# One transformer layer with windowed attention, gated linear attention and routed experts

A Trainium2 kernel in Tile, and a series of changes to it. Each change is traced through the code, then its result is given.

The kernel runs one layer over 1024 tokens: windowed attention, gated linear attention, sixteen experts that take 128 tokens each, a per-layer embedding gate and a final norm. Most matrix products on PE split each float32 operand into a high and a low float32r part and sum three matmuls, with the splits made on ScalarE and VectorE or GpSimd. Weights pass in pieces through SBUF pools such as `wraw`, `rawA` and `rawC`, and `cycle` picks the pool for each expert piece, while PSUM banks come from four tags with two slots each. DRAM tiles such as `h_d` and `pw_d` carry rows between phases, and the experts add their results to `h_d` by indirect DMA. Tracked data dependencies and slot releases order the work, and `on_pe` can also tie PE instructions to the order of the code.

## The inputs

The reference program's inputs, by name, type and shape:

~~~text
x: float32 [1, 1024, 1024]
p: float32 [1, 1, 1024, 256]
positions: int32 [1, 1024]
norm_mix: float32 [1, 1024]
w_in: float32 [1, 1024, 5920]
gla_gate_up_fwd: float32 [1, 16, 512]
gla_gate_bias_fwd: float32 [1, 512]
gla_gate_up_bwd: float32 [1, 16, 512]
gla_gate_bias_bwd: float32 [1, 512]
attn_sink: float32 [1, 8]
gla_norm: float32 [1, 1024]
w_branch_attn: float32 [1, 512, 1024]
w_branch_gla: float32 [1, 1024, 1024]
w_out: float32 [1, 1024, 1024]
norm_ffn: float32 [1, 1024]
w_router: float32 [1, 1024, 16]
w_exp_gate: float32 [1, 16, 1024, 1024]
w_exp_up: float32 [1, 16, 1024, 1024]
w_exp_down: float32 [1, 16, 1024, 1024]
norm_ple: float32 [1, 1024]
w_ple_gate: float32 [1, 1024, 1024]
w_ple: float32 [1, 256, 1024]
norm_final: float32 [1024]
~~~

## The kernel

This version passes the check below. Parts that the changes do not touch are left out, as marked.

~~~python
import math
from contextlib import ExitStack, contextmanager
from functools import partial
import concourse.bass as bass
import concourse.tile as tile
from concourse import mybir
from concourse._compat import with_exitstack
F32 = mybir.dt.float32
F32R = mybir.dt.float32r
BF16 = mybir.dt.bfloat16
I32 = mybir.dt.int32
U8 = mybir.dt.uint8
AF = mybir.ActivationFunctionType
ALU = mybir.AluOpType
PSUM = bass.MemoryType.PSUM
DRAM = bass.MemoryType.DRAM
X = mybir.AxisListType.X
T = 1024
NT = 8
D = 1024
KC = 8
EPS = 1e-6
NE = 16
INV_FREQ = [float(500000.0 ** (-i / 8.0)) for i in range(8)]
C_QA, C_KA, C_QG, C_KG, C_VG, C_RG, C_Z, C_GA, C_GG = 0, 512, 768, 1280, 1792, 2816, 3840, 3872, 4896
EDGE_SMALL = 24
SIZE = {F32: 4, F32R: 4, I32: 4, BF16: 2, U8: 1}
class Lines:
    def __init__(self, pool, behind=0):
        self.pool, self.behind = pool, behind
    def tile(self, shape, dt, behind=0, **kw):
        n = math.prod(shape[1:])
        if self.behind:
            at = behind // SIZE[dt]
            t = self.pool.tile([shape[0], n + self.behind // SIZE[dt]], dt, **kw)[:, at:at + n]
            return self.shaped(t, shape)
        per = 128 // SIZE[dt]
        if n % per == 0:
            return self.pool.tile(shape, dt, **kw)
        return self.shaped(self.pool.tile([shape[0], -(-n // per) * per], dt, **kw)[:, 0:n], shape)
    def shaped(self, t, shape):
        if len(shape) == 2:
            return t
        names = "abc"[:len(shape) - 1]
        return t.rearrange(f"p ({' '.join(names)}) -> p {' '.join(names)}", **dict(zip(names, shape[1:])))
@contextmanager
def lines(pool, behind=0):
    with pool as p:
        yield Lines(p, behind)
# ... lines 50 to 56 left out
):
# ... lines 58 to 64 left out
    def pool(name, bufs=1, side=None, space=None, behind=0):
        kw = {}
        if side:
            kw["side"] = side
        if space is not None:
            kw["space"] = space
        if space != DRAM:
            kw["reuse_waits"] = "tile"
        made = tc.tile_pool(name=name, bufs=bufs, **kw)
        return made if space is not None or name == "small" else lines(made, behind)
    ctx.enter_context(tc.tile_pool(name="edge", bufs=1, side="right")).tile([128, 24], F32, name="edge")
    const = ctx.enter_context(pool("const"))
    small = ctx.enter_context(pool("small", bufs=3))
    ctx.enter_context(tc.tile_pool(name="edge_small", bufs=1)).tile([128, EDGE_SMALL], F32, name="edge_small")
# ... lines 79 to 81 left out
    BUFS = {"mm": 2, "tr": 2, "a": 2, "b": 2}
    def bank(tag="mm"):
        return ps.tile([128, 512], F32, tag=tag, name="ps_" + tag, bufs=BUFS[tag])
    def bcast_row(ap1d, n):
        return bass.AP(tensor=ap1d.tensor, offset=ap1d.offset, ap=[[0, 128], [1, n]])
    in_order, behind = [False], [None]
    def on_pe(ins):
        if in_order[0]:
            if behind[0] is not None:
                tc.add_manual_dep(ins.ins, behind[0].name,
                                  mybir.DependencyInfo(mybir.DependencyClass.NoSync, mybir.DependencyReason.DATA),
                                  reason="program order")
            behind[0] = ins.ins
        return ins
    def matmul(*args, **kw):
        return on_pe(nc.tensor.matmul(*args, **kw))
    def turn(*args):
        return on_pe(nc.tensor.transpose(*args))
    def split(hi, lo, src, eng=nc.vector):
        return nc.scalar.copy(hi, src), eng.tensor_sub(lo, src, hi)
    def mm3(out_ps, sh, sl, mh, ml, start, stop):
        matmul(out_ps, sh, mh, start=start, stop=False)
        matmul(out_ps, sh, ml, start=False, stop=False)
        matmul(out_ps, sl, mh, start=False, stop=stop)
    def rstd_of(ssum, n, n_col=1, sp=None, eng=nc.vector):
        sp = sp or small
        shape = [128, n_col]
        v = sp.tile(shape, F32, name=f"rs_v{n_col}")
        eng.tensor_scalar(v, ssum, 1.0 / n, EPS, op0=ALU.mult, op1=ALU.add)
        y = sp.tile(shape, F32, name=f"rs_y{n_col}")
        t = sp.tile(shape, F32, name=f"rs_t{n_col}")
# ... lines 113 to 126 left out
    ident = const.tile([128, 128], F32, name="ident")
# ... lines 128 to 130 left out
    warm = const.tile([128, 1], F32, name="warm")
# ... lines 132 to 135 left out
    aT_h = aT_pool.tile([128, KC, T], F32R, name="aT_h")
    aT_l = aT_pool.tile([128, KC, T], F32R, name="aT_l")
    sinkb = const.tile([128, 8], F32, name="sinkb")
    cols = const.tile([128, 40], F32, name="cols")
    gnorm, nfcol, plcol, posc = cols[:, 0:8], cols[:, 16:24], cols[:, 24:32], cols[:, 32:40]
    bmask = const.tile([128, 128], U8, name="bmask")
    tri = const.tile([128, 128], BF16, name="tri")
    ones = const.tile([128, 128], BF16, name="ones")
    def small_constants(tmpc):
        gst = tmpc.tile([32, 128], F32, name="gst")
        for r, v in ((0, gla_norm), (8, bias_f), (12, bias_b), (16, norm_ffn), (24, norm_ple)):
            nc.scalar.dma_start(gst[r:r + v.shape[0] // 128], v.rearrange("(c p) -> c p", p=128))
        posi = tmpc.tile([8, 128], I32, name="posi")
        nc.scalar.dma_start(posi, positions.rearrange("(c p) -> c p", p=128))
        nc.scalar.dma_start(sinkb, bcast_row(sink, 8))
        posf = tmpc.tile([8, 128], F32, name="posf")
# ... lines 152 to 156 left out
        jp = tmpc.tile([128, 128], I32, name="jp")
# ... lines 158 to 162 left out
    cosT = const.tile([128, 8, 8], F32, name="cosT")
    sinT = const.tile([128, 8, 8], F32, name="sinT")
    iot = const.tile([128, 128], BF16, name="iot")
    nc.gpsimd.iota(iot, pattern=[[1, 128]], base=1, channel_multiplier=0, allow_small_or_imprecise_dtypes=True)
    tok = const.tile([128, NT, 2], BF16, name="tok")
    nc.gpsimd.iota(tok[:, :, 0], pattern=[[128, NT]], base=0, channel_multiplier=0, allow_small_or_imprecise_dtypes=True)
    nc.gpsimd.iota(tok[:, :, 1], pattern=[[0, NT]], base=0, channel_multiplier=1, allow_small_or_imprecise_dtypes=True)
    posT = const.tile([128, NT, NE], BF16, name="posT")
    TOK = 192
    whl = ctx.enter_context(pool("whl", bufs=4, behind=256))
    def piece(loads, kc=KC, n=256, hl=None, cuts=1, eng=nc.vector, behind=0):
        raw = wraw.tile([128, kc, n], F32, tag="raw", name="raw")
        h, l = [(hl or whl).tile([128, kc, n], F32R, tag=x if hl else "hi", name=x, behind=behind)
                for x in ("wh", "wl")]
        for i in range(cuts):
            ks = slice(i * kc // cuts, (i + 1) * kc // cuts)
            for c0, ap in loads:
                nc.sync.dma_start(raw[:, ks, c0:c0 + ap.shape[1]], ap.rearrange("(c p) n -> p c n", p=128)[:, ks])
        for i in range(cuts):
            ks = slice(i * kc // cuts, (i + 1) * kc // cuts)
            split(h[:, ks], l[:, ks], raw[:, ks], eng[i] if type(eng) is tuple else eng)
        return h, l
    def proj_tok(ps_ap, w, t, c0, n):
        tt = slice(t * 128, (t + 1) * 128)
        for k in range(KC):
            mm3(ps_ap, aT_h[:, k, tt], aT_l[:, k, tt], w[0][:, k, c0:c0 + n], w[1][:, k, c0:c0 + n],
                k == 0, k == KC - 1)
    def proj_T(ps_ap, w, half, c0, src=None, nk=KC):
        sh, sl = src or (aT_h, aT_l)
        tt = slice(half * 512, half * 512 + 512)
        for k in range(nk):
            mm3(ps_ap, w[0][:, k, c0:c0 + 128], w[1][:, k, c0:c0 + 128], sh[:, k, tt], sl[:, k, tt],
                k == 0, k == nk - 1)
    sZ = ExitStack()
    zp = sZ.enter_context(pool("zp"))
    em = zp.tile([128, 4, 2, 8], F32, name="em")
    sg_d = dram.tile([2, D, T], F32, name="sg_d")
    m1_d = dram.tile([D, T], F32, name="m1_d")
    oT_d = dram.tile([D, T], F32, name="oT_d")
    b_d = dram.tile([4, 4, 128, 512], F32, name="b_d")
    def gate_piece(g, q):
        base = (C_GA, C_GG)[g]
        return piece([(0, w_in[:, base + q * 256: base + (q + 1) * 256])])
# ... lines 206 to 223 left out
    new_sg = lambda: gp.tile([128, 2, 512], F32, tag="sgr", name="sgr", bufs=2)
    kT_h = atA.tile([128, 2, T], F32R, name="kT_h", bufs=1)
    kT_l = atA.tile([128, T], F32R, name="kT_l", bufs=1)
    va = atA.tile([128, NT, 128], F32, name="va", bufs=1)
    identb = atA.tile([128, 128], BF16, name="identb", bufs=1)
    nc.vector.tensor_copy(identb, ident)
    amask = atA.tile([128, 2, 128], BF16, name="amask", bufs=1)
# ... lines 231 to 235 left out
    nsink = atA.tile([128, 8], F32, name="nsink", bufs=1)
    def rope(dst, t, nh, pre):
# ... lines 238 to 241 left out
        tm = [atA.tile([128, nh, 8], F32, name=f"{pre}{i}", bufs=1) for i in range(4)]
# ... lines 243 to 248 left out
    def kv_tile(t):
        pq = bank("mm")
        proj_tok(pq[:, 0:256], w_kv, t, 0, 256)
        nc.vector.tensor_copy(va[:, t], pq[:, 128:256])
        kt = atA.tile([128, 128], F32, name="kt", bufs=1)
        nc.scalar.copy(kt, pq[:, 0:128])
        rope(kt, t, 2, "rk")
        return kt
    def k_turned(t, kt):
        pt = bank("a")
        tt = slice(t * 128, (t + 1) * 128)
        turn(pt[:, 0:128], kt, ident)
        for g in range(2):
            r, o = [slice(i * 64, i * 64 + 64) for i in (g, 1 - g)]
            nc.scalar.copy(kT_h[r, g, tt], pt[r, 0:128])
            nc.gpsimd.tensor_copy(kT_h[o, g, tt], kT_h[r, g, tt])
            nc.vector.tensor_sub(kT_l[r, tt], pt[r, 0:128], kT_h[r, g, tt])
    qts, qT, w_q = [], {}, []
    def q_proj(t):
        qt = qtp.tile([128, 512], F32, name="qt")
        pq = bank("b")
        for g in range(2):
            proj_tok(pq[:, g * 256:(g + 1) * 256], w_q[g], t, 0, 256)
        nc.scalar.copy(qt.rearrange("p (c g d) -> p g c d", g=2, d=64),
                       pq.rearrange("p (g c d) -> p g c d", g=2, d=64))
        rope(qt, t, 8, "rq")
        qts.append(qt)
    with pool("wqp", behind=256) as wqp, pool("pro", bufs=2) as pro, pool("pro1") as pro1:
        nmix = gp.tile([128, D], F32, tag="sgr", name="nmix", bufs=2)
        ss = pro1.tile([128, NT], F32, name="ssx")
        xts = []
        def load_x(t):
            xt = pro.tile([128, D], F32, name="xt", bufs=4)
            nc.sync.dma_start(xt, x[t * 128:(t + 1) * 128])
            xts.append(xt)
# ... lines 284 to 292 left out
        def norm_tile(t):
            if t + 4 < NT:
                load_x(t + 4)
            if t in (0, 1, 2, 4, 6):
                grp = range(t, t + (2 if t > 1 else 1))
                for u in grp:
                    junk = pro.tile([128, D], F32, name="a")
# ... lines 300 to 303 left out
            a = pro.tile([128, D], F32, name="a")
            if t:
                nc.vector.scalar_tensor_tensor(a, xts[t], rs[t], nmix, op0=ALU.mult, op1=ALU.mult)
            else:
                for cs, eng in ((slice(0, 512), nc.vector), (slice(512, D), nc.gpsimd)):
                    eng.tensor_mul(a[:, cs], xts[t][:, cs], nmix[:, cs])
                diag = pro1.tile([128, 128], F32, name="diag")
# ... lines 311 to 321 left out
        def rotary():
            invf = pro1.tile([128, 8], F32, name="invf")
            for i in range(8):
                nc.vector.memset(invf[:, i:i + 1], INV_FREQ[i])
            ang = pro1.tile([128, 8, 8], F32, name="ang")
            nrd = pro1.tile([128, 8, 8], F32, name="nrd")
            nc.vector.tensor_tensor(ang, posc.unsqueeze(2).to_broadcast([128, 8, 8]),
                                    invf.unsqueeze(1).to_broadcast([128, 8, 8]), op=ALU.mult)
            MAGIC = 12582912.0
# ... lines 331 to 354 left out
    zT = zu.tile([128, T], F32R, name="zT")
    U = zu.tile([128, 2, 512], F32R, name="U")
    def z_proj():
        with pool("zw") as zw:
            wz = zw.tile([128, KC, 32], F32, name="wz")
            nc.scalar.dma_start(wz, w_in[:, C_Z:C_Z + 32].rearrange("(c p) n -> p c n", p=128))
            wzp = zw.tile([128, KC, 64], F32R, name="wzp")
            split(wzp[:, :, 0:32], wzp[:, :, 32:64], wz)
            nc.gpsimd.memset(zT[96:128].bitcast(F32), 1.0)
            for half in range(2):
# ... lines 365 to 372 left out
                z2 = zw.tile([32, 512], F32, name="z2", bufs=2)
                nc.scalar.copy(z2, pz[32:64])
                z = zw.tile([32, 512], F32, name="z", bufs=2)
# ... lines 376 to 379 left out
            U0 = zw.tile([128, 2, 512], F32, name="U0")
# ... lines 381 to 387 left out
            ul = zw.tile([128, 2, 512], F32, name="ul")
            nc.vector.tensor_sub(ul, U0, U)
            pidx = zw.tile([128, 1], I32, name="pidx")
            nc.gpsimd.iota(pidx, pattern=[[0, 1]], base=0, channel_multiplier=1)
            lowm = zw.tile([128, 1], F32, name="lowm")
            nc.vector.tensor_scalar(lowm, pidx, 97.0, None, op0=ALU.is_equal)
            him = zw.tile([128, 1], F32, name="him")
# ... lines 395 to 401 left out
    with pool("lp") as lp:
        one = lp.tile([128, 128], F32, name="one")
        nc.gpsimd.memset(one, 1.0)
        for h in range(4):
            if h in (1, 3):
                gate_proj(0, h // 2 + 1, new_sg)
            lt = lp.tile([128, 4, 512], F32, name="lt", bufs=2)
            lm = lp.tile([128, 4, 512], F32, name="lm", bufs=2)
# ... lines 410 to 418 left out
            mid = small.tile([128, 4, 2, 2], F32, name="mid")
# ... lines 420 to 436 left out
    def q_tile(t):
        pt = bank("tr")
        for c in range(4):
            turn(pt[:, c * 128:(c + 1) * 128], qts[t][:, c * 128:(c + 1) * 128], ident)
        qhl = ap2.tile([128, 2, 4, 128], F32R, name="qT")
        pt = pt.rearrange("p (c t) -> p c t", c=4)
        for g in range(2):
            r, o = [slice(i * 64, i * 64 + 64) for i in (g, 1 - g)]
            nc.scalar.copy(qhl[r, g], pt[r])
            nc.vector.tensor_sub(qhl[o, g], pt[r], qhl[r, g])
        qT[t] = qhl
    atT = {}
    def attn_block(b):
        lo_b, hi_b = max(0, b - 1), min(NT - 1, b + 1)
        nk = hi_b - lo_b + 1
        if b % 4 == 0:
            atT[b // 4] = (ap2.tile([128, 4, 512], F32R, name="atT_h", bufs=1),
                           ap2.tile([128, 4, 512], F32R, name="atT_l", bufs=1))
# ... lines 455 to 459 left out
        for cp in range(2):
            cs = slice(2 * cp, 2 * cp + 2)
            sm = [[ap2.tile([128, 384], F32, name="sm", bufs=6) for _ in range(2)] for _ in range(2)]
            nmx = small.tile([128, 2, 2], F32, name="nmx")
            den = small.tile([128, 2, 2], F32, name="den")
# ... lines 465 to 483 left out
            es = small.tile([128, 2, 2], F32, name="es")
            nc.vector.tensor_add(es, sinks[0][:, :, cs], nmx)
            nc.scalar.activation(es, es, AF.Exp)
            rd = small.tile([128, 2, 2], F32, name="rd")
# ... lines 488 to 494 left out
            for j in range(nk):
# ... lines 496 to 500 left out
                pT = ap2.tile([128, 512], F32, name="PT", bufs=3)
# ... lines 502 to 508 left out
    def m1_half(half, q):
        wba_v = w_ba.rearrange("(g c d) n -> g d c n", g=2, d=64)
        hs = slice(half * 512, half * 512 + 512)
        raw = wraw.tile([128, 4, 512], F32, tag="raw", name="raw")
        for g in range(2):
            nc.sync.dma_start(raw[g * 64:(g + 1) * 64], wba_v[g][:, :, q * 512:(q + 1) * 512])
        wh, wl = [whl.tile([128, 4, 512], F32R, tag="hi", name=x) for x in ("wh", "wl")]
        split(wh, wl, raw)
        for c2 in range(2):
            sg = gp.tile([128, 2, 512], F32, tag="sgr", name="sgr", bufs=2)
# ... lines 519 to 540 left out
    gnh = g2.tile([128, 8], F32, name="gnh")
    nc.vector.tensor_scalar(gnh, gnorm, 0.5, None, op0=ALU.mult)
    def gla_head(h):
        hc = slice(h * 128, (h + 1) * 128)
        w_v = piece([(0, w_in[:, C_VG + h * 256:C_VG + (h + 1) * 256])], behind=TOK)
        v_h = g2.tile([128, NT, 256], F32R, name="v_h")
        v_l = g1.tile([128, NT, 256], F32R, name="v_l")
# ... lines 548 to 555 left out
        egm = g2.tile([128, 2, 8], F32, name="egm", bufs=2)
        Q = {}
        def half_qk(half):
            qr = g1.tile([128, 512], F32, name="qr")
            kr = g1.tile([128, 512], F32, name="kr")
            pq = bank()
            proj_T(pq, w_qk, half, 0)
            nc.scalar.mul(qr, pq, 128.0 ** -0.5)
            pk = bank()
            proj_T(pk, w_qk, half, 128)
            nc.scalar.copy(kr, pk)
            return qr, kr
        def quarter(u, qr, kr):
            ls = slice((u % 2) * 256, (u % 2) * 256 + 256)
            b = g1.tile([128, 512], F32, name="b", bufs=2)
            nc.sync.dma_start(b, b_d[h, u])
            ep = g1.tile([128, 2, 256], F32, name="ep", bufs=2)
            en = g1.tile([128, 2, 256], F32, name="en", bufs=2)
# ... lines 574 to 582 left out
            qf = (g2.tile([128, 256], F32R, name="qf_h", bufs=4), g2.tile([128, 256], F32R, name="qf_l", bufs=4))
            qb = (g1.tile([128, 256], F32R, name="qb_h", bufs=2), g1.tile([128, 256], F32R, name="qb_l", bufs=2))
# ... lines 585 to 590 left out
            ktk = (g1.tile([128, 2, 2, 128], F32R, name="ktk_h", bufs=2),
                   g1.tile([128, 2, 2, 128], F32R, name="ktk_l", bufs=2))
# ... lines 593 to 595 left out
        kvf = g2.tile([128, 7, 256], F32, name="kvf")
        oa = g2.tile([128, NT, 256], F32, name="oa")
        def state(prev, f, kv):
            w = g2.tile([128, 256], F32, name="st", bufs=2)
            if prev is None:
                nc.vector.tensor_copy(w, kv)
            else:
                nc.vector.scalar_tensor_tensor(w, prev[0], prev[1], kv, op0=ALU.mult, op1=ALU.add)
            sh = g2.tile([128, 256], F32R, name="sh", bufs=2)
            sl = g2.tile([128, 256], F32R, name="sl", bufs=2)
            nc.scalar.mul(sh, w, f)
            nc.vector.scalar_tensor_tensor(sl, w, f, sh.bitcast(F32), op0=ALU.mult, op1=ALU.subtract)
            return (w, f), (sh, sl)
        st, sp = None, None
        hq = {}
        def ensure(u):
            if u in Q:
                return
            if u // 2 not in hq:
                hq[u // 2] = half_qk(u // 2)
            quarter(u, *hq[u // 2])
        AM = {}
        def intra(u):
# ... lines 619 to 625 left out
            am = g2.tile([128, 2, 128], F32, name="am")
# ... lines 627 to 629 left out
            amh = g1.tile([128, 2, 128], F32R, name="amh")
            aml = g1.tile([128, 2, 128], F32R, name="aml")
# ... lines 632 to 634 left out
        for u in (3, 2, 1, 0):
# ... lines 636 to 638 left out
            for j in (1, 0):
# ... lines 640 to 643 left out
                if n > 0:
                    mm3(pk[:, 1], ktk[0][:, 1, j], ktk[1][:, 1, j], v_h[:, n], v_l[:, n], True, True)
                    ensure((n - 1) // 2)
                    f = small.tile([128, 1], F32, name="fb")
# ... lines 648 to 661 left out
        for n in range(1, 8):
            f = small.tile([128, 1], F32, name="ff")
# ... lines 664 to 670 left out
        rT = g2.tile([128, 2, T], F32, name="rT")
        for c in range(2):
            for half in range(2):
                pr = bank()
                proj_T(pr, w_r, half, c * 128)
                th = g2.tile([128, 512], F32, name="th")
# ... lines 677 to 679 left out
        dst = rT if h < 3 else wraw.tile([128, 2, T], F32, tag="raw", name="raw")
        ss = small.tile([128, NT], F32, name="ss8")
        for n in range(NT):
            jk = g2.tile([128, 256], F32, tag="am", name="jk")
# ... lines 684 to 707 left out
    def slot(p, shape, dt=F32):
        return p.tile([128, *shape], dt, tag="hi" if p is whl else "raw", name="slot")
    def parts(raw, shape, pools, eng=nc.vector):
        hi, lo = [slot(p, shape, F32R) for p in pools]
        nc.scalar.copy(hi, raw)
        if eng is None:
            nc.vector.tensor_sub(lo[:, 0:2], raw[:, 0:2], hi[:, 0:2])
            nc.gpsimd.tensor_sub(lo[:, 2:4], raw[:, 2:4], hi[:, 2:4])
        else:
            eng.tensor_sub(lo, raw, hi)
        return hi, lo
    last_load = [None]
    def loaded(p, shape, ap, queue=nc.sync):
        raw = slot(p, shape)
        last_load[0] = queue.dma_start(raw, ap.rearrange("(c p) n -> p c n", p=128)).ins
        return raw
    def mpiece(w, k0, c0, rawp, pools, eng=nc.vector, gain=None, queue=nc.sync):
        raw = loaded(rawp, (4, 512), w[k0 * 128:(k0 + 4) * 128, c0:c0 + 512], queue)
        if gain is None:
            return parts(raw, (4, 512), pools, eng)
        hi, lo = [slot(p, (4, 512), F32R) for p in pools]
        for k in range(4):
            g = gain[:, k0 + k:k0 + k + 1]
            nc.scalar.mul(hi[:, k], raw[:, k], g)
            nc.vector.scalar_tensor_tensor(lo[:, k], raw[:, k], g, hi[:, k].bitcast(F32), op0=ALU.mult, op1=ALU.subtract)
        return hi, lo
    LL, AA = (whl, whl), (rawA, rawA)
    def bg_load(q, p):
        return loaded(p, (KC, 256), w_bg[:, q * 256:(q + 1) * 256])
# ... lines 737 to 742 left out
    with pool("sgp", bufs=2, side="right") as sgp:
        gate_proj(1, 3, lambda: [sgp.tile([128, 512], F32, name="sgh") for _ in range(2)], w_g)
# ... lines 745 to 749 left out
    for q in range(4):
# ... lines 751 to 755 left out
        for half in range(2):
            hs = slice(half * 512, half * 512 + 512)
            sg = mg.tile([128, 2, 512], F32, name="sg2")
            m1 = mg.tile([128, 2, 512], F32, name="m1r")
# ... lines 760 to 786 left out
    TW = D + NE + 1
    h_d = dram.tile([T, D], F32, name="h_d")
    pw_d = dram.tile([T, D], F32, name="pw_d")
    xn_d = dram.tile([T, TW], F32, name="xn_d")
# ... lines 791 to 794 left out
    nffn = o2.tile([128, D], F32, name="nffn", bufs=1)
    nc.sync.dma_start(nffn, bcast_row(norm_ffn, D))
    wr = o1.tile([128, KC, 32], F32, name="wr")
    nc.vector.memset(wr, 0.0)
    nc.sync.dma_start(wr[:, :, 0:NE], w_router.rearrange("(c p) e -> p c e", p=128))
    affA = o1.tile([128, NT, NE], F32, name="affA")
# ... lines 801 to 803 left out
    cand = {t: o1.tile([128, 128 // cut[t]], F32, name=f"cand{t}") for t in (0, 4, 6, 7)}
    cand |= {1: cand[0], 2: cand[0], 3: cand[0], 5: cand[4]}
    group = {0: 0, 1: 1, 2: 2, 3: 3, 4: 0, 5: 2, 6: 0, 7: 0}
    top, b1, b2, part, other = [o1.tile([128, 128], F32, name=x) for x in ("top", "b1", "b2", "part", "other")]
    for z in (*[cand[t] for t in (0, 4, 6, 7)], other):
        nc.gpsimd.memset(z, 0.0)
    def largest(src, dst, n):
        for r in range(n // 8):
            m8 = dst[:, 8 * r:8 * r + 8]
            nc.vector.max(m8, src)
            if r < n // 8 - 1:
                nc.vector.match_replace(out=src, in_to_replace=m8, in_values=src, imm_value=-1.0)
    def larger(dst, a, b):
        nc.vector.tensor_tensor(dst, a, b[:, ::-1], op=ALU.max)
    def ordered(b, s):
        cur = 0
        while s:
            v = b[cur].rearrange("p (g a s) -> p g a s", a=2, s=s)
            w = b[1 - cur].rearrange("p (g a s) -> p g a s", a=2, s=s)
            nc.vector.tensor_tensor(w[:, :, 0], v[:, :, 0], v[:, :, 1], op=ALU.max)
            nc.vector.tensor_tensor(w[:, :, 1], v[:, :, 0], v[:, :, 1], op=ALU.min)
            cur = 1 - cur
            s //= 2
        return b[cur]
    def joined(dst, a, b, free):
        n = a.shape[-1]
        b = b[:, ::-1]
        nc.vector.tensor_tensor(dst[:, 0:n], a, b, op=ALU.max)
        nc.vector.tensor_tensor(dst[:, n:2 * n], a, b, op=ALU.min)
        return ordered([dst, free], n // 2)
    def beside(src, n, pairs):
        for a, b in pairs:
            nc.vector.tensor_copy(other[a * 32:a * 32 + 16, 0:n], src[b * 32:b * 32 + 16, 0:n])
    def sorted_tiles(t):
        c = cand[t]
        n = 128 // cut[t]
        if n == 128:
            for i in range(2):
                largest(c[:, i * 64:i * 64 + 64], part[:, i * 64:i * 64 + 64], 64)
            return joined(b1, part[:, 0:64], part[:, 64:128], b2)
        largest(c, part[:, 0:n], n)
        beside(part, n, ((0, 1), (2, 3)))
        return joined(b1[0:80, 0:2 * n], part[0:80, 0:n], other[0:80, 0:n], b2[0:80, 0:2 * n])
    def merged(a, b, p, to):
        larger(part[p], a, b)
        return ordered([part[p], to[p]], 64)
    def four_tiles():
        s = sorted_tiles(0)
        beside(s, 128, ((0, 1), (2, 3)))
        s = merged(s[0:80], other[0:80], slice(0, 80), b2)
        beside(s, 128, ((0, 2),))
        merged(s[0:NE], other[0:NE], slice(0, NE), top)
    def two_tiles():
        s = sorted_tiles(4)
        beside(s, 128, ((0, 2),))
        s = merged(s[0:NE], other[0:NE], slice(0, NE), b2)
        merged(top[0:NE], s, slice(0, NE), top)
    def one_tile(t):
        s = sorted_tiles(t)
        beside(s, 64, ((0, 2),))
        return joined(cand[0][0:NE], s[0:NE, 0:64], other[0:NE, 0:64], top2[0:NE])
    top2 = o1.tile([128, 128], F32, name="top2")
    def msplit(t):
        hl = slot(rawB, (2, KC, 128), F32R)
        split(hl[:, 0], hl[:, 1], mT[t // 2][:, :, t % 2 * 128:t % 2 * 128 + 128])
        return hl
    def p_load(r, t0):
        nc.sync.dma_start(r, p[t0 * 128:(t0 + 4) * 128].rearrange("(c p) n -> p c n", p=128))
        return r
    def p_turned(raw, pT):
        for g in range(2):
            pt = bank("tr")
            for c in range(4):
                turn(pt[:, c * 128:(c + 1) * 128],
                                    raw[:, 2 * g + c // 2, c % 2 * 128:c % 2 * 128 + 128], ident)
            sl = slice(2 * g, 2 * g + 2)
            split(pT[:, 0, sl], pT[:, 1, sl], pt.rearrange("p (t c k) -> p t c k", t=2, c=2))
    def p_product(pw, pT, wp, i, halves=range(2)):
        for c in halves:
            cc = slice(c * 512, c * 512 + 512)
            po = bank("b")
            for k in range(2):
                mm3(po, pT[:, 0, i, k], pT[:, 1, i, k], wp[0][:, k, cc], wp[1][:, k, cc], k == 0, k == 1)
            nc.scalar.mul(pw[:, i % 2, cc], po, 0.5)
    hts, rss, logits, hl = {}, {}, {}, {0: msplit(0)}
    def w_half(t, c, between):
        tt = slice(t * 128, (t + 1) * 128)
        if c == 0:
            hts[t] = o2.tile([128, D], F32, name="ht")
            nc.sync.dma_start(hts[t], x[tt])
            if t + 1 < NT:
                hl[t + 1] = msplit(t + 1)
        ht = hts[t]
        mh, ml = hl[t][:, 0], hl[t][:, 1]
        po = bank("mm")
        for k in range(KC):
            if k in between:
                between[k]()
            w = wo[k // 4, c]
            mm3(po, mh[:, k], ml[:, k], w[0][:, k % 4], w[1][:, k % 4], k == 0, k == KC - 1)
        cc = slice(c * 512, c * 512 + 512)
        nc.vector.scalar_tensor_tensor(ht[:, cc], po, 0.5, ht[:, cc], op0=ALU.mult, op1=ALU.add)
        if c == 1:
            nc.gpsimd.dma_start(h_d[tt], ht)
            ss = small.tile([128, 1], F32, name="ss")
            junk = o2.tile([128, D], BF16, name="junk", bufs=1)
# ... lines 910 to 912 left out
    def h_turned(t):
        hT = hTs[t] = o2.tile([128, KC, 128], F32, name="hT", bufs=1)
        for g in range(2):
            pt = bank("tr")
            for c in range(4):
                turn(pt[:, c * 128:(c + 1) * 128],
                                    hts[t][:, (g * 4 + c) * 128:(g * 4 + c + 1) * 128], ident)
            nc.scalar.copy(hT[:, g * 4:g * 4 + 4], pt.rearrange("p (c t) -> p c t", c=4))
    def router(t):
        hT = hTs[t]
        pl = bank("a")
        for k in range(KC):
            g = slice(k % 4 * 32, k % 4 * 32 + 32)
            matmul(pl[g, 0:128], wr[:, k], hT[:, k], start=k < 4, stop=k >= 4)
        logits[t] = lg4 = o2.tile([128, 128], F32, name="lg4", bufs=1)
        nc.scalar.copy(lg4, pl[:, 0:128])
    def affinities(t):
        rs = rss[t]
        pa = bank("a")
        turn(pa[:, 0:128], logits[t], ident)
        lg = small.tile([128, NE], F32, name="lg")
        nc.vector.tensor_reduce(lg, pa[:, 0:128].rearrange("p (g e) -> p e g", g=4)[:, 0:NE], axis=X, op=ALU.add)
        nmx = small.tile([128, 1], F32, name="nmx1")
# ... lines 936 to 938 left out
        den = small.tile([128, 1], F32, name="den1")
        nc.scalar.activation(aff, lg, AF.Exp, bias=nmx, scale=rs, accum_out=den)
        rd = small.tile([128, 1], F32, name="rd1")
        nc.vector.reciprocal(rd, den)
        nc.vector.tensor_scalar(aff, aff, rd, None, op0=ALU.mult)
    def aff_turned(t):
# ... lines 945 to 955 left out
        xa = o2.tile([128, TW], F32, name="xa", bufs=1)
# ... lines 957 to 968 left out
    for t in range(NT):
# ... lines 970 to 975 left out
        if t == 2:
            p_raw = slot(rawX, (2, 4, 256))
            for i in range(2):
                p_load(p_raw[:, i], 4 * i)
            wp = parts(loaded(rawX, (2, D), w_ple), (2, D), (rawC, rawC))
        if t in (4, 5):
            pTs.append(slot(rawC, (2, 4, 2, 128), F32R))
            p_turned(p_raw[:, t - 4], pTs[-1])
    def p_half(n):
        nonlocal pw
        i, c = n // 2, n % 2
        if n % 4 == 0:
            pw = slot(rawX, (2, D))
        p_product(pw, pTs[i // 4], wp, i % 4, (c,))
        if n % 4 == 3:
            nc.scalar.dma_start(pw_d[(i - 1) * 128:(i + 1) * 128].rearrange("(c p) n -> p c n", p=128), pw)
    pw = None
    p_half(0)
    for f, more in ((h_turned, (1,)), (router, (2,)), (affinities, (3, 4)), (aff_turned, (5, 6, 7))):
        f(NT - 1)
        for n in more:
            p_half(n)
    for n in range(8, 12):
        p_half(n)
    last = one_tile(NT - 1)
    sO.close()
    eg = ctx.enter_context(pool("eg", bufs=2))
    gtl = o1.tile([NE, 2, 128], F32, name="gtl")
    cg = o1.tile([NE, 2], F32, name="cg")
# ... lines 1005 to 1008 left out
    pt = bank("a")
    for i in range(2):
        turn(pt[:, i * NE:(i + 1) * NE], cg[:, i:i + 1].to_broadcast([NE, 128]), ident[0:NE, 0:NE])
    p_half(12)
    thr = o1.tile([128, 2, NE], F32, name="thr")
    nc.vector.tensor_copy(thr, pt[:, 0:2 * NE].rearrange("p (i e) -> p i e", i=2))
    msk = o1.tile([128, 2, NT, NE], BF16, name="msk")
# ... lines 1016 to 1023 left out
        for a in range(2):
            matmul(prv[:, a, t + 1:NT], ones, msk[:, a, t:t + 1].to_broadcast([128, n, NE]),
                             start=False, stop=t == NT - 2 and a == 1)
    p_half(13)
    p_half(14)
    pr = pr[:, 0:256].rearrange("p (a t e) -> p a t e", a=2, t=NT)
    sl0 = o1.tile([128, NT, NE], F32, name="sl0")
    sl1 = o1.tile([128, NT, NE], F32, name="sl1")
# ... lines 1032 to 1034 left out
    nc.vector.tensor_tensor(posT, sl0, sl1, op=ALU.add)
    st = {}
    idxs = eg.tile([128, NE], I32, name="idxs", bufs=1)
    def tokens(e):
        oh = eg.tile([128, NT, 128], BF16, name="oh", bufs=1)
        nc.vector.tensor_tensor(oh, posT[:, :, e:e + 1].to_broadcast([128, NT, 128]),
                                iot.unsqueeze(1).to_broadcast([128, NT, 128]), op=ALU.is_equal)
        pi = bank("a")
        for t in range(NT):
            (nc.tensor.matmul if e else matmul)(pi[:, 0:2], oh[:, t], tok[:, t], start=t == 0, stop=t == NT - 1)
        idx = idxs[:, e:e + 1]
        ins = nc.vector.tensor_scalar(idx, pi[:, 0:1], pi[:, 1:2], None, op0=ALU.add).ins
        st[e] = dict(idx=idx)
        return ins
    def gather(e):
        xg = st[e]["xg"] = eg.tile([128, TW], F32, name="xg", bufs=1)
        return nc.gpsimd.indirect_dma_start(
            out=xg, out_offset=None, in_=xn_d[:, :],
            in_offset=bass.IndirectOffsetOnAxis(ap=st[e]["idx"][:, 0:1], axis=0)).ins
    found = tokens(0)
    gathered = gather(0)
    p_half(15)
    so1.close()
    sE = ExitStack()
    e2 = sE.enter_context(pool("e2", side="right"))
    rawD = ctx.enter_context(pool("rawD"))
    cycle = [wraw] * 2 + [rawB] * 2 + [rawA] * 4 + [rawD] + [rawC] * 4 + [rawX] * 2
    n_pieces = [0]
    def next_pool():
        n_pieces[0] += 1
        return cycle[(n_pieces[0] - 1) % len(cycle)]
    def turned(src, th, tl, g, tag):
        pt = bank(tag)
        for c in range(4):
            turn(pt[:, c * 128:(c + 1) * 128],
                                      src[:, (g * 4 + c) * 128:(g * 4 + c + 1) * 128], ident)
        return split(th[:, g * 4:g * 4 + 4], tl[:, g * 4:g * 4 + 4], pt.rearrange("p (c t) -> p c t", c=4))
    def quarter_of(po, src, w, q):
        n = n_pieces[0]
        with tc.issue_after(gathered) if 12 <= n < 16 else ExitStack():
            raw = loaded(next_pool(), (2, D), w[q * 256:q * 256 + 256], nc.gpsimd if 12 <= n < 16 else nc.sync)
        hi, lo = [slot(rawE if n % 3 == 2 else whl, (2, D), F32R) for _ in range(2)]
        with ExitStack() as es:
            if n < 3:
# ... lines 1079 to 1081 left out
        for k in range(2):
            kk = 2 * q + k
            for c in range(2):
                cc = slice(c * 512, c * 512 + 512)
                first, last = kk == 0, kk == KC - 1
                matmul(po[c], src[0][:, kk], hi[:, k, cc], start=first, stop=False)
                matmul(po[c], src[0][:, kk], lo[:, k, cc], start=False, stop=False)
                matmul(po[c], src[1][:, kk], hi[:, k, cc], start=False, stop=last)
    def hl_pair(po, name, **kw):
        return [po.tile([128, KC, 128], F32R, name=name + x, **kw) for x in ("_h", "_l")]
    n_banks, lo_ins = [0], [None]
    def two_banks():
        n_banks[0] += 1
        return [bank("mm" if n_banks[0] % 2 else "b") for _ in range(2)]
    def begin(e):
        st[e]["xt"] = hl_pair(e2, "xt")
        col = st[e]["col"] = eg.tile([128, NE + 1], F32, name="col", bufs=NE)
        for g in range(2):
            here, _ = turned(st[e]["xg"], *st[e]["xt"], g, "a")
        with tc.issue_after(here.ins):
            nc.scalar.copy(col, st[e]["xg"][:, D:TW])
    def gate(e, after):
        s = st[e]
        s["hid"] = e2.tile([128, D], F32, name="hid")
        pg = two_banks()
        for q in range(4):
            quarter_of(pg, s["xt"], w_eg[e], q)
            if q in after:
                after[q]()
        for c in range(2):
            cc = slice(c * 512, c * 512 + 512)
            nc.scalar.activation(s["hid"][:, cc], pg[c], AF.Silu, scale=s["col"][:, NE:NE + 1])
    def up(e, after):
        s = st[e]
        pu = two_banks()
        for q in range(4):
            quarter_of(pu, s["xt"], w_eu[e], q)
            if q in after:
                after[q]()
        for c in range(2):
            cc = slice(c * 512, c * 512 + 512)
            nc.vector.scalar_tensor_tensor(s["hid"][:, cc], pu[c], s["col"][:, NE:NE + 1], s["hid"][:, cc],
                                           op0=ALU.mult, op1=ALU.mult)
    def down_half(e, c, po, after=()):
        s = st[e]
        cc = slice(c * 512, c * 512 + 512)
        for k2 in range(2):
            n = n_pieces[0]
            raw = loaded(next_pool(), (4, 512), w_ed[e][k2 * 512:k2 * 512 + 512, cc])
            hi, lo = [slot(rawE if n % 3 == 2 else whl, (4, 512), F32R) for _ in range(2)]
            split(hi, lo, raw)
            for k in range(4):
                kk = 4 * k2 + k
                mm3(po, s["hT"][0][:, kk], s["hT"][1][:, kk], hi[:, k], lo[:, k], kk == 0, kk == KC - 1)
            for f in after if k2 == 0 else ():
                f()
        nc.scalar.mul(s["y"][:, cc], po, s["col"][:, e:e + 1])
        nc.gpsimd.indirect_dma_start(out=h_d[:, :].rearrange("t (c n) -> (t c) n", c=2), in_=s["y"][:, cc],
                                     in_offset=None, compute_op=ALU.add,
                                     out_offset=bass.IndirectOffsetOnAxis(ap=idx2[:, e % 2, c:c + 1], axis=0))
    def hidden_turned(e):
        st[e]["hT"] = hl_pair(e2, "hT" if e < NE - 1 else "xt")
        for g in range(2):
            turned(st[e]["hid"], *st[e]["hT"], g, "tr")
    def down(e, after):
        s = st[e]
        pd = two_banks()
        for q in range(4):
            quarter_of(pd, s["hT"], w_ed[e], q)
            if q in after:
                after[q]()
        y = e2.tile([128, D], F32, name="y")
        for c in range(2):
            nc.scalar.mul(y[:, c * 512:c * 512 + 512], pd[c], s["col"][:, e:e + 1])
        nc.gpsimd.indirect_dma_start(out=h_d[:, :], in_=y, in_offset=None, compute_op=ALU.add,
                                     out_offset=bass.IndirectOffsetOnAxis(ap=s["idx"][:, 0:1], axis=0))
    def tokens_of(e, after=None):
        if e < NE:
            with tc.issue_after(after) if after else ExitStack():
                tokens(e)
    def ahead(e):
        if e < NE:
            begin(e)
        if e + 1 < NE:
            gather(e + 1)
    def first_tokens():
        tokens_of(1, lo_ins[0])
        gather(1)
        tokens_of(2)
# ... lines 1171 to 1176 left out
    def turned_half(ht, nT, g):
        pt = bank("tr")
        for c in range(4):
            turn(pt[:, c * 128:(c + 1) * 128], ht[:, (g * 4 + c) * 128:(g * 4 + c + 1) * 128], ident)
        split(nT[0][:, g * 4:g * 4 + 4], nT[1][:, g * 4:g * 4 + 4], pt.rearrange("p (c t) -> p c t", c=4))
    def rows(rp, src, t, cc=slice(None), r=None, queue=nc.sync):
        r = rp.tile([128, 2, D], F32, tag="raw", name="raw") if r is None else r
        queue.dma_start(r[:, :, cc], src[t * 128:(t + 2) * 128, cc].rearrange("(c p) n -> p c n", p=128))
        return r
    e0, e1 = NE - 2, NE - 1
    po = two_banks() + two_banks()
    idx2 = eg.tile([128, 2, 2], I32, name="idx2", bufs=1)
    for e in (e0, e1):
        for c in range(2):
            nc.vector.tensor_scalar(idx2[:, e % 2, c:c + 1], st[e]["idx"], 2.0, float(c), op0=ALU.mult, op1=ALU.add)
    for e, name in ((e0, "y"), (e1, "hid")):
        st[e]["y"] = e2.tile([128, D], F32, name=name) if e == e0 else None
    LO, HI = slice(0, 512), slice(512, D)
    hs_, nTs = {}, {}
    def first_rows():
        st[e1]["y"] = e2.tile([128, D], F32, name="hid")
    down_half(e0, 0, po[0], (partial(hidden_turned, e1), first_rows))
    down_half(e1, 0, po[2])
    r01 = rows(rawD, h_d, 0, LO, queue=nc.gpsimd)
    hs_.update({0: r01[:, 0], 1: r01[:, 1]})
    cycle = [rawX] * 2 + [wraw] * 2
    down_half(e0, 1, po[1])
    def first_turn(t):
        nT = slot(whl, (2, KC, 128), F32R)
        nTs[t] = nT[:, 0], nT[:, 1]
        turned_half(hs_[t], nTs[t], 0)
    down_half(e1, 1, po[3], (partial(first_turn, 0),))
    first_turn(1)
    sE.close()
    f2 = ctx.enter_context(pool("f2", bufs=2, side="right"))
    wg = {}
    for k in range(2):
        for c in range(2):
            pl = AA if c else (wraw if k else rawB,) * 2
            wg[k, c] = mpiece(w_pg, 4 * k, 512 * c, rawX if k else rawC, pl, gain=plcol)
    pws = {}
    for t in (0, 2):
        r = rows(rawX, pw_d, t)
        pws.update({t: r[:, 0], t + 1: r[:, 1]})
        if t == 0:
            rows(rawD, h_d, 0, HI, r01)
    for t in (2, 4, 6):
        r = rows(rawC, h_d, t)
        hs_.update({t: r[:, 0], t + 1: r[:, 1]})
        if t == 2:
            nfin = slot(rawC, (2, D))[:, 0]
            nc.sync.dma_start(nfin, bcast_row(norm_final, D))
        else:
            r = rows(rawE, pw_d, t)
            pws.update({t: r[:, 0], t + 1: r[:, 1]})
    F = {}
    def front(t):
        ht = hs_[t]
        if t not in nTs:
            nTs[t] = hl_pair(f2, "nT")
            turned_half(ht, nTs[t], 0)
        turned_half(ht, nTs[t], 1)
        junk = f2.tile([128, D], BF16, name="junk", bufs=1)
        ss = small.tile([128, 1], F32, name="ssf")
        nc.scalar.activation(junk, ht, AF.Square, accum_out=ss)
        rs = rstd_of(ss, D)
        rh = small.tile([128, 1], F32, name="rsh", bufs=4)
        nc.vector.tensor_scalar(rh, rs, 0.5, None, op0=ALU.mult)
        F[t] = rh
    def columns(t):
        return [(0, 512), (512, 256), (768, 256)] if t == NT - 1 else [(0, 512), (512, 512)]
    def product(po, t, c0, n, ks):
        for k in ks:
            w = wg[k // 4, c0 // 512]
            ws = slice(c0 % 512, c0 % 512 + n)
            mm3(po[:, 0:n], nTs[t][0][:, k], nTs[t][1][:, k], w[0][:, k % 4, ws], w[1][:, k % 4, ws],
                k == 0, k == KC - 1)
    def ple(t, begun=None):
        tt = slice(t * 128, (t + 1) * 128)
        ht, rh, pw = hs_[t], F[t], pws[t]
        last = t == NT - 1
        ss = small.tile([128, 3], F32, name="ss3")
        for i, (c0, n) in enumerate(columns(t)):
            po = begun[i] if begun else bank("b" if t % 2 else "mm")
            product(po, t, c0, n, range(4 if begun else 0, KC))
            cc = slice(c0, c0 + n)
            sg = f2.tile([128, 512], F32, name="sg3")[:, 0:n]
            nc.scalar.activation(sg, po[:, 0:n], AF.Tanh, scale=rh)
            nc.vector.scalar_tensor_tensor(sg, sg, 1.0, pw[:, cc], op0=ALU.add, op1=ALU.mult)
            nc.vector.tensor_add(ht[:, cc], ht[:, cc], sg)
            nc.scalar.activation(sg, ht[:, cc], AF.Square, accum_out=ss[:, i:i + 1])
        sm = small.tile([128, 1], F32, name="ssm")
        nc.vector.tensor_reduce(sm, ss[:, 0:len(columns(t))], axis=X, op=ALU.add)
        rs = rstd_of(sm, D)
        for c in range(2):
            cc = slice(c * 512, c * 512 + 512)
            nc.vector.scalar_tensor_tensor(ht[:, cc], ht[:, cc], rs, nfin[:, cc], op0=ALU.mult, op1=ALU.mult)
            (nc.sync if last else nc.gpsimd).dma_start(out[tt, cc], ht[:, cc])
    begun = {}
    for t in range(2):
        begun[t] = [bank("b" if t else "mm") for _ in range(2)]
        for po, (c0, n) in zip(begun[t], columns(t)):
            product(po, t, c0, n, range(4))
    front(0)
    front(1)
    for t in range(NT):
        if t + 2 < NT:
            front(t + 2)
        ple(t, begun.get(t))
_INS = ['x', 'p', 'positions', 'norm_mix', 'w_in', 'gla_gate_up_fwd', 'gla_gate_bias_fwd',
        'gla_gate_up_bwd', 'gla_gate_bias_bwd', 'attn_sink', 'gla_norm', 'w_branch_attn',
        'w_branch_gla', 'w_out', 'norm_ffn', 'w_router', 'w_exp_gate', 'w_exp_up', 'w_exp_down',
        'norm_ple', 'w_ple_gate', 'w_ple', 'norm_final']
_OUTS = [((1, 1024, 1024), 'float32')]
def kernel(**inputs):
# ... lines 1292 to 1298 left out
    for name in _INS:
        a = _np.ascontiguousarray(inputs[name])
        arrays[f"in_{name}_dram"] = a
        args.append(nc.dram_tensor(f"in_{name}_dram", a.shape, _mybir.dt.from_np(a.dtype), kind="ExternalInput").ap())
    for i, (shape, dtype) in enumerate(_OUTS):
        dt = _mybir.dt.from_np(_np.dtype(dtype))
        args.append(nc.dram_tensor(f"out_{i}_dram", shape, dt, kind="ExternalOutput").ap())
# ... lines 1306 to 1311 left out
~~~

## The check

Each version is built for the chip and then run in the instruction-level simulator with its race detector on. The run must end, and the outputs must be finite and agree with the reference within bounds. A version can fail by a data race (a PSUM bank conflict among them), a semaphore race, a deadlock, NaN or inf, wrong values, a read of memory that it has not written, or a refusal by the build. The simulator fills memory that was never written with NaN and refuses most reads of bytes that still belong to an earlier tile. Tile gives a tile its slot at its first write; tiles of one tag take their slots in the order in which the code first writes them, while other ready work may be reordered; a deadlock over slots is found when the kernel is built.

## Change 1, to the kernel above

~~~diff
--- before.py
+++ after.py
@@ -1041,7 +1041,7 @@
                                 iot.unsqueeze(1).to_broadcast([128, NT, 128]), op=ALU.is_equal)
         pi = bank("a")
         for t in range(NT):
-            (nc.tensor.matmul if e else matmul)(pi[:, 0:2], oh[:, t], tok[:, t], start=t == 0, stop=t == NT - 1)
+            nc.tensor.matmul(pi[:, 0:2], oh[:, t], tok[:, t], start=t == 0, stop=t == NT - 1)
         idx = idxs[:, e:e + 1]
         ins = nc.vector.tensor_scalar(idx, pi[:, 0:1], pi[:, 1:2], None, op0=ALU.add).ins
         st[e] = dict(idx=idx)
~~~

The change issues the matmuls of `tokens(0)` through `nc.tensor.matmul`, as those of every other expert already are, so they no longer pass through `on_pe`. Two things are to be checked: whether data dependencies alone place these matmuls correctly between the writes of `oh` and the read of `pi`, and whether the `bank("a")` slot for `pi` comes free under every PE order now allowed.

Each of the eight matmuls reads `oh[:, t]` and `tok[:, t]` and writes `pi[:, 0:2]`. `oh` comes from one `nc.vector.tensor_tensor` over `posT`, so none of them can run before the ranks exist. All eight write the same two columns, so write-after-write keeps `start=t == 0` first, and the `tensor_scalar` into `idx` reads both columns after the eighth. `p_half(15)` may now run among them, but its sums go to `bank("b")`. A bank tile is 512 F32, a whole 2 KiB bank, and the Trainium skill's page "PSUM — Partial Sum Buffer" states that a starting matmul clears flags only in the bank it writes. The sum stays whole.

Tag `a` has two slots, granted in the order of first writes. The tenants before `pi`, such as `pt` with its copy into `thr`, have their readers above `tokens(0)`, and those need neither `pi` nor `p_half(15)`. Expert 0's turns in `begin` need `xg`, hence `idx`, so they cannot take the slot first. Removing an edge adds no wait.

Verdict: it passes the check.

Result: the version passed the check.

## Change 2, to the kernel above

~~~diff
--- before.py
+++ after.py
@@ -1179,9 +1179,9 @@
         for c in range(4):
             turn(pt[:, c * 128:(c + 1) * 128], ht[:, (g * 4 + c) * 128:(g * 4 + c + 1) * 128], ident)
         split(nT[0][:, g * 4:g * 4 + 4], nT[1][:, g * 4:g * 4 + 4], pt.rearrange("p (c t) -> p c t", c=4))
-    def rows(rp, src, t, cc=slice(None), r=None, queue=nc.sync):
+    def rows(rp, src, t, cc=slice(None), r=None):
         r = rp.tile([128, 2, D], F32, tag="raw", name="raw") if r is None else r
-        queue.dma_start(r[:, :, cc], src[t * 128:(t + 2) * 128, cc].rearrange("(c p) n -> p c n", p=128))
+        nc.sync.dma_start(r[:, :, cc], src[t * 128:(t + 2) * 128, cc].rearrange("(c p) n -> p c n", p=128))
         return r
     e0, e1 = NE - 2, NE - 1
     po = two_banks() + two_banks()
@@ -1197,36 +1197,32 @@
         st[e1]["y"] = e2.tile([128, D], F32, name="hid")
     down_half(e0, 0, po[0], (partial(hidden_turned, e1), first_rows))
     down_half(e1, 0, po[2])
-    r01 = rows(rawD, h_d, 0, LO, queue=nc.gpsimd)
-    hs_.update({0: r01[:, 0], 1: r01[:, 1]})
-    cycle = [rawX] * 2 + [wraw] * 2
     down_half(e0, 1, po[1])
     def first_turn(t):
         nT = slot(whl, (2, KC, 128), F32R)
         nTs[t] = nT[:, 0], nT[:, 1]
         turned_half(hs_[t], nTs[t], 0)
+    r01 = rows(rawC, h_d, 0, LO)
+    hs_.update({0: r01[:, 0], 1: r01[:, 1]})
     down_half(e1, 1, po[3], (partial(first_turn, 0),))
     first_turn(1)
     sE.close()
     f2 = ctx.enter_context(pool("f2", bufs=2, side="right"))
     wg = {}
     for k in range(2):
-        for c in range(2):
-            pl = AA if c else (wraw if k else rawB,) * 2
-            wg[k, c] = mpiece(w_pg, 4 * k, 512 * c, rawX if k else rawC, pl, gain=plcol)
+        for c, pl in ((0, (wraw, rawB)), (1, AA)):
+            wg[k, c] = mpiece(w_pg, 4 * k, 512 * c, rawX, pl, gain=plcol)
+    nfin = slot(rawD, (2, D))[:, 0]
+    nc.sync.dma_start(nfin, bcast_row(norm_final, D))
     pws = {}
     for t in (0, 2):
         r = rows(rawX, pw_d, t)
         pws.update({t: r[:, 0], t + 1: r[:, 1]})
-        if t == 0:
-            rows(rawD, h_d, 0, HI, r01)
+    rows(rawC, h_d, 0, HI, r01)
     for t in (2, 4, 6):
         r = rows(rawC, h_d, t)
         hs_.update({t: r[:, 0], t + 1: r[:, 1]})
-        if t == 2:
-            nfin = slot(rawC, (2, D))[:, 0]
-            nc.sync.dma_start(nfin, bcast_row(norm_final, D))
-        else:
+        if t > 2:
             r = rows(rawE, pw_d, t)
             pws.update({t: r[:, 0], t + 1: r[:, 1]})
     F = {}
~~~

The change drops the `queue` argument of `rows`, moves `r01` to `rawC` and `nfin` to `rawD`, keeps the original `cycle`, and reassigns the pools of the `w_pg` pieces. Two things are to be checked: whether each read of `h_d` into `r01` follows all scatter-adds to that half, and whether `rawC` can hold `r01`, the last `down_half` pieces and the later rows without a circular wait.

`idx2` holds 2·idx + c, so `down_half` with c = 0 adds to columns 0–511 and with c = 1 to columns 512–1023. The `LO` load follows both c = 0 calls in the code, and the `HI` load follows both c = 1 calls. Every scatter names all of `h_d` as output, so each load waits for the adds before it. The Trainium skill's page "DMA: Bandwidth & Descriptors" states that the completion semaphore, not a shared queue, orders such DMAs, so dropping `queue` loses nothing. The only add after the `LO` load touches the other columns.

Gate, up and down take four pieces each, so the last eight are 184–191, positions 4–11 of the 15-entry `cycle`: four `rawA`, one `rawD`, three `rawC`. `rawC` serves piece 189, `r01`, pieces 190 and 191, then three `rows`. Both parts of `wp` and one of `pTs` lay in `rawC` at once, so it has at least three slots. A piece ends with its `split`, so the pieces pass beside `r01`, and at worst the last rows wait for `ple(1)`, which does not read them. `nfin` follows piece 188 in `rawD`, and the `w_pg` parts follow finished pieces in `wraw`, `rawB` and `rawA`. No tenant waits for a later one.

Verdict: it passes the check.

Result: the version passed the check.

## Change 3, on top of change 2

~~~diff
--- before.py
+++ after.py
@@ -1041,7 +1041,7 @@
                                 iot.unsqueeze(1).to_broadcast([128, NT, 128]), op=ALU.is_equal)
         pi = bank("a")
         for t in range(NT):
-            (nc.tensor.matmul if e else matmul)(pi[:, 0:2], oh[:, t], tok[:, t], start=t == 0, stop=t == NT - 1)
+            nc.tensor.matmul(pi[:, 0:2], oh[:, t], tok[:, t], start=t == 0, stop=t == NT - 1)
         idx = idxs[:, e:e + 1]
         ins = nc.vector.tensor_scalar(idx, pi[:, 0:1], pi[:, 1:2], None, op0=ALU.add).ins
         st[e] = dict(idx=idx)
~~~

The change replaces the choice between `nc.tensor.matmul` and `matmul` in `tokens` by `nc.tensor.matmul` alone, taking the matmuls of expert 0 out of the program-order chain. Two things are to be checked: whether the slot of `pi` under tag `a` can be granted without waiting on later chained PE work, and whether `gather(0)` still follows the complete sum that gives `idx`.

Tag `a` has two slots, and `pi` is first written by the matmul with t = 0, which needs `oh` and through it `posT`. Its predecessors under `a` end with readers above `tokens(0)`; `pt`, for one, ends with the copy into `thr`. An edge made by `on_pe` always leads back to an instruction written earlier, so those readers depend only on work above them. The next chained work, `p_half(15)`, takes tag `b` and fills `pw`. It neither holds nor asks for a slot of `a`, so `pi` is granted one without it.

`gather(0)` reads its offsets from `st[e]["idx"]`, a column of `idxs`. That column is written by the `tensor_scalar` that adds `pi[:, 0:1]` and `pi[:, 1:2]`, and all eight matmuls write both. Writing the same columns keeps them in code order, and the Trainium skill's page "TensorE: Matmul & The Clock Gate" states that matmuls start and complete in program order. The read therefore follows the eighth term, and the gather follows the read.

Verdict: it passes the check.

Result: the version passed the check.

## Change 4, to the kernel above

~~~diff
--- before.py
+++ after.py
@@ -1272,17 +1272,12 @@
             cc = slice(c * 512, c * 512 + 512)
             nc.vector.scalar_tensor_tensor(ht[:, cc], ht[:, cc], rs, nfin[:, cc], op0=ALU.mult, op1=ALU.mult)
             (nc.sync if last else nc.gpsimd).dma_start(out[tt, cc], ht[:, cc])
-    begun = {}
-    for t in range(2):
-        begun[t] = [bank("b" if t else "mm") for _ in range(2)]
-        for po, (c0, n) in zip(begun[t], columns(t)):
-            product(po, t, c0, n, range(4))
     front(0)
     front(1)
     for t in range(NT):
         if t + 2 < NT:
             front(t + 2)
-        ple(t, begun.get(t))
+        ple(t)
 _INS = ['x', 'p', 'positions', 'norm_mix', 'w_in', 'gla_gate_up_fwd', 'gla_gate_bias_fwd',
         'gla_gate_up_bwd', 'gla_gate_bias_bwd', 'attn_sink', 'gla_norm', 'w_branch_attn',
         'w_branch_gla', 'w_out', 'norm_ffn', 'w_router', 'w_exp_gate', 'w_exp_up', 'w_exp_down',
~~~

The change removes the early half products held in `begun` for the first two row tiles, so that `ple` computes all of each product itself. Two things are to be checked: whether each accumulation in `ple` starts at `k == 0` and covers all `KC` terms, and whether the `mm` and `b` banks it takes come free in the order in which `front` and `ple` now run.

With `begun` at `None`, `po` is a fresh bank and `product` runs over `range(0, KC)`, k = 0 to 7. `mm3` issues three matmuls per k, 24 in all; only the first has start set, through `k == 0`, and only the last has stop. `wg[k // 4, c0 // 512]` supplies k = 0–3 and k = 4–7 in turn. Both halves of `nTs[t]` are written by `first_turn` or `front(t)`, earlier in the code, so each sum is complete.

Even t takes tag `mm` and odd t tag `b`, two slots each. Their tenants before `ple` are the four banks of `po`, two per tag, which end with `nc.scalar.mul` in `down_half`. A bank of `ple` ends with its Tanh, which needs the sum, `rh` from `front(t)` and an `sg3` slot that earlier columns free. For t = 7 the third column group waits for the first group's Tanh. Of the bank tags `front` takes only `tr`, whose two slots hold both halves of one row tile. The copies of `front(t + 2)` into `nT` may wait for the products of `ple(t)`, and those need no `tr` bank, so no circle arises.

Verdict: it passes the check.

Result: the version passed the check.

## Change 5, on top of change 2

~~~diff
--- before.py
+++ after.py
@@ -1140,7 +1140,7 @@
                                      in_offset=None, compute_op=ALU.add,
                                      out_offset=bass.IndirectOffsetOnAxis(ap=idx2[:, e % 2, c:c + 1], axis=0))
     def hidden_turned(e):
-        st[e]["hT"] = hl_pair(e2, "hT" if e < NE - 1 else "xt")
+        st[e]["hT"] = hl_pair(e2, "hT")
         for g in range(2):
             turned(st[e]["hid"], *st[e]["hT"], g, "tr")
     def down(e, after):
~~~

The change makes `hidden_turned` allocate its pair under the name `hT` for every expert, where the last expert previously used `xt`. Two things are to be checked: whether all readers of `e0`'s `hT` can finish before `e1`'s pair must be written, and whether the `whl` and `rawE` slots needed by `down_half(e0, 1, po[1])` come free independently of `e1`'s `hT`.

`e2` is made with the default `bufs=1`, so `hT_h` and `hT_l` have one slot each. `e0`'s pair holds them and is read by `down_half(e0, 0, po[0], ...)` and by `down_half(e0, 1, po[1])`. `hidden_turned(e1)` runs inside the first of these, after `k2 == 0`, and its copies now ask for the same slots. They must wait for the last product of `down_half(e0, 1, po[1])`.

Gate and up of sixteen experts and `down` of fourteen take 16·8 + 14·4 = 184 pieces. `down_half(e1, 0, po[2])` therefore takes pieces 186 and 187, with remainders 0 and 1 by three, so both pairs come from `whl` and fill its four slots. `down_half(e0, 1, po[1])` takes piece 188 in `rawE` and piece 189, remainder 0, in `whl`.

Piece 189's `split` waits for a `whl` slot. Those four slots are read by `e1`'s first products, which need `e1`'s `hT`. That pair waits for `e0`'s `hT`, which is still to be read with piece 189. The circle is closed and the build deadlocks.

Verdict: it deadlocks.

Result: the version deadlocked.

~~~text
DeadlockException: Deadlock detected!
Tile hT_h_14254 (needed by I-14261, InstTensorCopy from kernel.py::101) is waiting for a slot of tag 'hT_h' (without tag= or offset=, a tile's tag is its name) of pool 'e2' (bufs=1); all of that tag's slots are held by hT_h_14096.
Tile slot_14353 (needed by I-14355, InstTensorCopy from kernel.py::101) is waiting for a slot of tag 'hi' of pool 'whl' (bufs=4); all of that tag's slots are held by slot_14295, slot_14296, slot_14313, slot_14314.
If the tiles on a line above must be live at the same time, raise bufs= for their tag or give some of them another tag.
  line 1302, in kernel: with _tile.TileContext(nc) as tc:
~~~
